# A change to a kernel

A Trainium2 kernel in raw Bass. Each change is traced through the code before it is run; then its result is given, and at the end why.

## The inputs

From the reference program:

~~~python
D_MODEL = 1024
BATCH = 1
SEQ = 512
DEPTH = 2
CHUNK = 64
N_META = 16
Q_BLOCK = 128
N_MIXERS = 3
NEG_INF = -1e30
REL_BUCKETS = 32
REL_MAX_DIST = 128
REL_HEADS = 16
D_FF = 2816
A_HEADS = 8
A_HD = 64
A_VD = 2 * A_HD
B_HEADS = 16
B_Q_RANK = 256
B_KV_RANK = 256
B_VD = 64
IDX_HEADS = 8
IDX_DIM = 64
TOPK_MAX = 256
C_Q_HEADS = 16
C_KV_HEADS = 2
C_GROUP = C_Q_HEADS // C_KV_HEADS
C_HD = 64
WINDOW = 128
WINDOW_CHUNKS = -(-WINDOW // CHUNK)
C_BEHIND = WINDOW_CHUNKS * CHUNK
DEPTH_2 = 1
HEAD_DIM = 64
ATTN_PATTERNS = ((128, 1), (512, 4), (2048, 16))
N_PATTERNS = 3
HEADS_PER_PATTERN = 4
N_ATTN_HEADS = N_PATTERNS * HEADS_PER_PATTERN
ATTN_WIDTH = N_ATTN_HEADS * HEAD_DIM
ATTN_OUT_WIDTH = HEADS_PER_PATTERN * HEAD_DIM
N_KEYS = ATTN_PATTERNS[0][0] // ATTN_PATTERNS[0][1] + 1
REL_MAX_DIST_2 = 2048
SSM_GROUP = 16
SSM_STATE = 64
SSM_WIDTH = 512
SSM_GROUPS = SSM_WIDTH // SSM_GROUP
DT_MIN = 1e-3
DT_MAX = 1e-1
MEM_LEN = 256
XATTN_HEADS = 4
XATTN_HEAD_DIM = 128
def setup_inputs(seed=0):
    out = dict(first_inputs(seed))
    for name, value in second_inputs(seed + 1).items():
        if name != "x":
            out[name + "_2"] = value
    return out
def setup_inputs(seed=0):
    import zlib
    import numpy as np
    out = dict(_drawn_inputs(seed))
    spreads = {}
    factors = {'a_lambda': 3.415,
     'b_q_norm': 8.0,
     'ffn1_norm_2': 8.0,
     'mix_norm_2': 8.0,
     'ssm_a_re_2': 64.0,
     'ssm_a_im_2': 35.472,
     'ssm_log_dt_2': 41.12,
     'ssm_b_re_2': 52.808,
     'ssm_b_im_2': 50.616,
     'ssm_c_re_2': 51.896,
     'ssm_c_im_2': 50.04,
     'mem_norm_2': 8.0,
     'ffn2_norm_2': 24.288,
     'final_norm_2': 7.944,
     'rel_table_2': 3.618}
    for name, (base, spread) in spreads.items():
        noise = np.random.default_rng([zlib.crc32(name.encode()), seed]).standard_normal(out[name].shape)
        drawn = base * np.exp(spread * noise) if base else spread * noise
        out[name] = __import__('jax').numpy.asarray(drawn.astype(out[name].dtype))
    for name, factor in factors.items():
        out[name] = (out[name] * factor).astype(out[name].dtype)
    return out
~~~

## The kernel

This version passes the check below. Parts that the changes do not touch are left out, as marked.

~~~python
import math
from contextlib import ExitStack
import numpy as np
import concourse.bass as bass
from concourse import mybir
F32 = mybir.dt.float32
F32R = mybir.dt.float32r
I32 = mybir.dt.int32
ALU = mybir.AluOpType
ACT = mybir.ActivationFunctionType
AX = mybir.AxisListType
P = 128
D = 1024
KC = D // P
META = 16
SEQ = 512
# ... lines 17 to 24 left out
B_HEADS = 16
# ... lines 26 to 44 left out
STAGE_SEMS = {
# ... lines 46 to 48 left out
    "a_": (
        "c_in c_bw c_dot c_exp w0 w1 w2 w3 rounded split sq_a nsum varied tok_mm tok_root tok_on proj_mm ev_q ev_v "
        "summed h_var rooted qk_on v_turn v_nat scored logits expd weighed turned pt_there "
        "pv_mm o_sq o_sum o_root o_on m_scored m_logits m_expd m_weighed m_turned m_pt m_pv m_sq m_sum m_root "
        "m_on oh ol_p ol_d hm lm added"),
    "fb_": FFN_SEMS,
    "b_": (
        "c_bw uq0 uq1 uq2 uv_there"),
    "bl_": (
        "there_g there_i there_cq there_kv there_q sq_a sq_d summed rooted normed idx_mm cq_mm kv_mm took "
# ... lines 59 to 65 stand in the diff
        "c_in w0 w1 w2 w3 rounded split x_hi x_lo sq_a summed rooted normed chunk_mm u_ready b_wid c_wid b_turned "
        "c_turned b_taken c_taken shape tn0 tn1 rotated bu_mm scanned y_mm y_pre gated"),
    "d_": (
        "c_bd c_mem w0 w1 w2 w3 rounded split m_hi m_lo m_sq m_part m_mm m_root m_on proj_mm ev_a "
        "ev_d v_turn v_there scored logits expd weighed turned pt_there pv_mm took x_scored x_max x_exp "
        "x_weighed x_turned x_pt x_pv x_took"),
    "g_": (
        "w0 w1 w2 f1 f2 f3 t0 t1 rounded split s_hi s_lo mm gated used merged m_hi m_lo o_mm added"),
# ... lines 74 to 80 left out
def build(nc, x_t, meta_t, mem_t, bias_onehot, dil_onehot, rel_bias, dil_table, gains, wi, wo, w_out,
          a_qkv, a_lambda, a_qk_gain, a_subln, b_in, b_idx, b_uq, b_qidx, b_uv, b_gains,
          s_u, s_a, s_b, s_c, s_d, d_qkv, x_qkv, gate_w, merge_w, out):
    top = ExitStack()
    with top:
        def sb(ctx, name, shape, dt=F32):
            return ctx.enter_context(nc.sbuf_tensor(name, shape, dt))
        armed = {}
        def arm(pool, *tags):
            for tag in tags:
                hold = ExitStack()
# ... lines 92 to 96 left out
        def sems(ctx, tag):
            hold, got = armed.pop(tag)
            ctx.callback(hold.close)
            return got
# ... lines 101 to 104 left out
        acc = top.enter_context(nc.psum_tensor("acc", [P, 8, 512], F32))
# ... lines 106 to 131 left out
        with ExitStack() as st:
# ... lines 133 to 138 left out
            loaded, filled, vec_mm, vec_ev, zeroed, moved = sems(st, "c_")
# ... lines 140 to 205 left out
        def ffn_stage(tag, at, n, parts, following, beside=(), ahead=None, held=None, onward=None):
# ... lines 207 to 210 left out
            UP, DN = KC * 2 * P, HF * P
            LOADS, SLOT_LOADS = FC + 2 * KC, HF + KC
            FIRST = (4, 2)
            EXTRA = sum(FIRST) - 2
            last_part = len(parts) - 1
            with ExitStack() as st:
# ... lines 217 to 233 left out
                (w0, w1, f0, f1, f2, f3, f4, f5, rounded, split, x_hi, x_lo, squared, sq_on, summed, rooted, up_mm,
                 up_free, up_gate, up_silu, up_prod, g_hi, g_lo, dn_mm, dn_h) = sems(st, tag)
# ... lines 236 to 245 left out
                def piece(b, j):
                    w_ = UP // FIRST[b]
                    return slice(j * w_, (j + 1) * w_)
# ... lines 249 to 252 left out
                with nc.Block() as block:
# ... lines 254 to 302 left out
                    def _(pe):
# ... lines 304 to 306 left out
                        def up_step(p, b, a, k):
                            wv, lv = weights_of(b)
                            for x, part in ((wv, xh), (wv, xl), (lv, xh)):
                                for q, (t0, w) in enumerate(pieces):
                                    last = pe.matmul(acc[:, up_base(p, b) + 2 * a + q, 0:w], x[:, k, a, :],
                                                     part[:, k, t0:t0 + w],
                                                     start=k == 0 and part is xh and x is wv,
                                                     stop=k == KC - 1 and x is lv)
# ... lines 315 to 343 left out
                        for p in range(len(parts)):
# ... lines 345 to 355 left out
                            with pe.Fori(0, KC // 2) as i:
                                for u in range(2):
                                    pe.wait_ge(dn_h, 1 + KC * p + 2 * i + u)
                                    for b in range(2):
# ... lines 360 to 362 left out
                                        for f in range(HF):
                                            fs = slice(f * P, f * P + P)
                                            for x, part in ((wh, gh), (wh, gl), (wl, gh)):
                                                for q, (t0, w) in enumerate(pieces):
                                                    last = pe.matmul(
                                                        acc[:, down_base(p) + 2 * u + q, 0:w], x[:, b, fs],
                                                        part[:, b * HF + f, t0:t0 + w],
                                                        start=b == 0 and f == 0 and x is wh and part is gh,
                                                        stop=b == 1 and f == HF - 1 and x is wl)
# ... lines 372 to 470 left out
                    def _(dve):
                        def split_weights(b, n_, done):
                            dve.wait_ge(rounded, done)
                            dve.tensor_tensor(wl[:, b, 0:n_], raw[:, b, 0:n_], wh[:, b, 0:n_].bitcast(F32),
                                              ALU.subtract).then_inc(split, 1)
                        def split_piece(b, j):
                            dve.wait_ge(rounded, piece_done(b, j))
                            dve.tensor_tensor(wl[:, b, piece(b, j)], piece_of_raw(b, j),
                                              wh[:, b, piece(b, j)].bitcast(F32), ALU.subtract).then_inc(split, 1)
                        def rest_of_x(p, k):
                            dve.wait_ge(x_hi, 1 + KC * p + k + 1)
                            dve.scalar_tensor_tensor(xl[:, k, :], h[:, k, at:at + n], gain[:, parts[p][1], k:k + 1],
                                                     xh[:, k, :].bitcast(F32), ALU.mult,
                                                     ALU.subtract).then_inc(x_lo, 1)
# ... lines 485 to 494 left out
                        def chunk(p, i, b, size):
# ... lines 496 to 508 left out
                            dve.tensor_tensor(gl[:, gf, :].rearrange("p a c -> p (a c)"), prod[:, :],
                                              gh[:, gf, :].rearrange("p a c -> p (a c)").bitcast(F32),
                                              ALU.subtract).then_inc(g_lo, 1)
                            dve.drain()
                        def rest_of_onward_x(k):
                            dve.wait_ge(x_hi, 1 + KC * len(parts) + k + 1)
                            dve.scalar_tensor_tensor(xl[:, k, :], h[:, k, at:at + n], gain[:, onward.gain, k:k + 1],
                                                     xh[:, k, :].bitcast(F32), ALU.mult,
                                                     ALU.subtract).then_inc(x_lo, 1)
                        def rest_of_onward_weights(j):
                            dve.wait_ge(rounded, loads_done(last_part, FC + 2 * KC - 1) + j + 1)
                            cols = slice(j * KC * P, (j + 1) * KC * P)
                            dve.tensor_tensor(wl[:, 0, cols], raw[:, 0, cols], wh[:, 0, cols].bitcast(F32),
                                              ALU.subtract).then_inc(split, 1)
# ... lines 523 to 593 left out
        def diff_stage(held):
# ... lines 595 to 598 left out
            with ExitStack() as st:
# ... lines 600 to 632 left out
                (c_in, c_bw, c_dot, c_exp, w0, w1, w2, w3, rounded, split, sq_a, nsum, varied, tok_mm, tok_root, tok_on, proj_mm,
                 ev_q, ev_v, summed, h_var, rooted, qk_on, v_turn, v_nat, scored, logits, expd, weighed,
                 turned, pt_there, pv_mm, o_sq, o_sum, o_root, o_on, m_scored, m_logits, m_expd, m_weighed, m_turned,
                 m_pt, m_pv, m_sq, m_sum, m_root, m_on, oh, ol_p, ol_d, hm, lm, added) = sems(st, "a_")
# ... lines 637 to 656 left out
                with nc.Block() as block:
                    @block.sync
                    def _(sp):
                        def weights(c):
# ... lines 661 to 670 left out
                        for c in range(RING, RING + MADE):
                            weights(c)
                        load_bias(sp, bw, c_bw)
                        for c in range(RING + MADE, NW):
                            sp.wait_ge(split, made(c - RING))
                            weights(c)
                        fetch_first(sp, 1)
                    @block.gpsimd
                    def _(pool):
                        def split_weights(c):
                            pool.wait_ge(rounded, made(c))
                            pool.tensor_tensor(wl[:, c % RING, :], raw[:, c % RING, :],
                                               wh[:, c % RING, :].bitcast(F32), ALU.subtract).then_inc(split, 1)
                        for c in range(MADE, HD3 + RING):
                            split_weights(c)
                        for k in range(BY_POOL):
                            pool.wait_ge(oh, 1 + k + 1)
                            pool.tensor_tensor(xl[:, k, META:], o[:, k, META:], xh[:, k, META:].bitcast(F32),
                                               ALU.subtract).then_inc(ol_p, 1)
# ... lines 690 to 693 left out
                    def _(pe):
                        def product(c, b, to):
                            a, n = pieces[b]
                            for k in range(KC):
                                ks = slice(k * P, k * P + P)
                                for x, part in ((wh, xh), (wh, xl), (wl, xh)):
                                    last = pe.matmul(to, x[:, c % RING, ks], part[:, k, a:a + n],
                                                     start=k == 0 and x is wh and part is xh,
# ... lines 702 to 729 left out
                        def scores(n, t):
# ... lines 731 to 733 left out
                            def one(m, to, at, first, end):
                                ms = slice(64 * m, 64 * m + 64)
# ... lines 736 to 743 left out
                        def turn(n, t):
# ... lines 745 to 753 left out
                            last.then_inc(turned, 1)
                        def outputs(n):
# ... lines 756 to 760 left out
                            last.then_inc(pv_mm, 1)
# ... lines 762 to 814 left out
                        def out_part(c, b, heads):
                            a, n = pieces[b]
                            for k in heads:
# ... lines 818 to 821 left out
                                ks = slice(k * P, k * P + P)
                                for x, part in ((wh, xh), (wh, xl), (wl, xh)):
                                    last = pe.matmul(acc[:, 2 * (c % 4) + b, 0:n], x[:, (HD3 + c) % RING, ks],
                                                     part[:, k, a:a + n], start=k == 0 and x is wh and part is xh,
                                                     stop=k == KC - 1 and x is wl)
# ... lines 827 to 836 left out
                        for m in range(2):
                            for hd in range(A_HEADS):
                                ms = slice(64 * m, 64 * m + 64)
# ... lines 840 to 854 left out
                        for hd in range(A_HEADS):
                            hs = slice(hd * META, (hd + 1) * META)
# ... lines 857 to 862 left out
                        for hd in range(A_HEADS):
                            hs = slice(hd * META, (hd + 1) * META)
# ... lines 865 to 898 left out
                    def _(act):
# ... lines 900 to 931 left out
                        def exps(n, t):
# ... lines 933 to 937 left out
                            last.then_inc(expd, 1)
                        def spread(n, t):
                            act.wait_ge(turned, 1 + step(n, t))
                            if n:
                                act.wait_ge(pv_mm, 1 + n)
# ... lines 943 to 947 left out
                        def take_output(n):
                            act.wait_ge(pv_mm, 1 + n + 1)
# ... lines 950 to 1026 left out
                    def _(dve):
# ... lines 1028 to 1048 left out
                        def weigh(n, t):
                            s, keys = t % 2, META + t * P
                            dve.wait_ge(expd, 1 + step(n, t))
# ... lines 1052 to 1054 left out
                            if step(n, t) > 2:
                                dve.wait_ge(turned, 1 + step(n, t) - 2)
# ... lines 1057 to 1085 left out
                        def rest_of_output(k):
                            dve.wait_ge(oh, 1 + k + 1)
                            dve.tensor_tensor(xl[:, k, META:], o[:, k, META:], xh[:, k, META:].bitcast(F32),
                                              ALU.subtract).then_inc(ol_d, 1)
# ... lines 1090 to 1102 left out
                        dve.scalar_tensor_tensor(nlam[:, :], lam_exp[:, 1:2], -LAMBDA_INIT, lam_exp[:, 0:1],
                                                 ALU.add, ALU.subtract)
# ... lines 1105 to 1109 left out
                        for n in range(A_HEADS):
# ... lines 1111 to 1115 left out
                            if not ahead:
# ... lines 1117 to 1124 left out
                                dve.tensor_tensor(lgm[:, :, :, :], lgm[:, :, :, :], mxm[:, :, :].unsqueeze(3).to_broadcast(
                                    [META, 2, A_HEADS, META]), ALU.subtract).then_inc(m_logits, 1)
# ... lines 1127 to 1159 left out
                        dve.tensor_tensor(xl[:, :, 0:META], o[:, :, 0:META], xh[:, :, 0:META].bitcast(F32),
                                          ALU.subtract).then_inc(lm, 1)
# ... lines 1162 to 1180 left out
        def dsa_stage():
            with ExitStack() as st:
                mix = sb(st, "b_mix", [P, KC, SEQ])
                bw = sb(st, "b_bw", [P, HEADS, TOK])
                ckv = sb(st, "b_ckv", [P, 2, TOK])
                vals = sb(st, "b_vals", [P, QT, B_HEADS * 64])
                valm = sb(st, "b_valm", [META, B_HEADS * 64])
# ... lines 1188 to 1192 left out
                uv = mix[:, 0:4, :].rearrange("p k t -> p (k t)").rearrange("p (h n) -> p h n", h=B_HEADS)
                c_bw, uq0, uq1, uq2, uv_there = sems(st, "b_")
                uq_there = [uq0, uq1, uq2]
                with ExitStack() as s2:
                    latents(s2, ckv, g_lat, widx, eps_q, uv, bw, c_bw, early, uq_there, uv_there)
                with ExitStack() as s2:
                    latent_heads(s2, ckv, vals, valm, g_lat, widx, eps_q, mb, mix, uv, bw, c_bw, early, uq_there, uv_there)
        def latents(st, ckv, g_lat, widx, eps_q, uv, bw, c_bw, early, uq_there, uv_there):
# ... lines 1201 to 1213 left out
            (there_g, there_i, there_cq, there_kv, there_q, sq_a, sq_d, summed, rooted, normed, idx_mm, cq_mm,
             kv_mm, took, gained, kidx_sum, q_sums, kv_sum, kidx_root, q_mean, q_root, kv_root, weighed, kidx_on, ckv_on,
             qidx_mm) = sems(st, "bl_")
# ... lines 1217 to 1222 left out
            with nc.Block() as block:
# ... lines 1224 to 1326 left out
                def _(dve):
# ... lines 1328 to 1351 left out
                    dve.reciprocal(s_q[:, :], s_q[:, :])
                    dve.tensor_scalar(eps_q[:, :], mean_q[:, :], EPS, None, ALU.mult)
                    dve.drain()
                    dve.scalar_tensor_tensor(
                        widx[:, :, :], acc[:, 4, 64:64 + QT * IDX_HEADS].rearrange("p (i h) -> p i h", i=QT),
# ... lines 1357 to 1363 stand in the diff
            nmx = sb(st, "l_nmx", [P, 8])
            den = sb(st, "l_den", [P, 8])
            rden = sb(st, "l_rden", [P, 8])
            qidx, kidx, act_r, sq, sq_sum, qn, w_uq = early_parts(early)
            WIDTHS = [keys for _, _, keys, _ in REAL_TILES]
            LG_HEAD = sum(WIDTHS)
            PT_AT = 2 * LG_HEAD
            PTM_AT = PT_AT + 2 * QT * SEQ
            WO_AT = EARLY - 2 * KC * P
            pt = early[:, PT_AT:PTM_AT].rearrange("p (u j q) -> p u j q", u=2, j=QT)
# ... lines 1374 to 1380 stand in the diff
            NT = len(REAL_TILES)
            STEPS_ = [(hd, t) for hd in range(B_HEADS) for t in range(NT)]
            LAST = len(STEPS_)
            jobs, of_tile = [], []
# ... lines 1385 to 1400 left out
            OUT_BANK = (0, 1)
# ... lines 1402 to 1406 left out
            with nc.Block() as block:
                @block.sync
                def _(sp):
                    for hd in range(3, B_HEADS):
                        sp.wait_ge(q_mm, 1 + hd - 2)
                        sp.dma_start(w_uq[:, hd % 3, :], b_uq[hd]).then_inc(uq_there[hd % 3], 16)
# ... lines 1413 to 1419 stand in the diff
                def _(pool):
                    for hd in range(B_HEADS):
                        pool.wait_ge(squared, 1 + hd + 1)
                        if hd >= 2:
# ... lines 1424 to 1429 stand in the diff
                    def query(hd):
                        wv = w_uq[:, hd % 3, :].rearrange("p (k c) -> p k c", k=2)
                        pe.wait_ge(uq_there[hd % 3], 1 + 16 * (hd // 3 + 1))
                        if hd >= 2:
# ... lines 1434 to 1439 left out
                    def sums(hd):
                        pe.wait_ge(added_sq, 1 + hd + 1)
                        for t in range(NT):
                            last = pe.matmul(acc[:, 7, B_HEADS * t + hd:B_HEADS * t + hd + 1], sq_sum[:, hd % 2, t * P:(t + 1) * P],
                                             ones[:, 0:1], start=True, stop=True)
                        last.then_inc(ssq_mm, 1)
                    def index_scores(n):
                        i, hd, a, b = jobs[n]
                        hs = slice(64 * (hd % 2), 64 * (hd % 2) + 64)
# ... lines 1449 to 1462 left out
                    def scores(g):
                        hd, t = STEPS_[g]
                        _, q0, keys, _ = REAL_TILES[t]
                        for a in range(0, keys, BANK):
                            b = min(keys, a + BANK)
                            for r in range(2):
                                last = pe.matmul(flat[:, BANK * t + a:BANK * t + b],
                                                 q_all[:, 2 * hd + r, q0 - META:q0 - META + P], ckv[:, r, a:b],
                                                 start=r == 0, stop=r == 1)
                        last.then_inc(scored, 1)
                    def turn(g):
                        hd, t = STEPS_[g]
                        pe.wait_ge(weights, 1 + g + 1)
                        if g >= 2:
                            pe.wait_ge(pt_ready, 1 + g - 1)
                        if t == NT - 1 and hd:
                            pe.wait_ge(mixed, 1 + hd)
# ... lines 1480 to 1485 left out
                        last.then_inc(turned, 1)
                    def outputs(hd):
                        u = hd % 2
                        hs = slice(hd * 64, hd * 64 + 64)
                        pe.wait_ge(pt_ready, 1 + NT * (hd + 1))
# ... lines 1491 to 1494 left out
                        last.then_inc(pv_mm, 1)
                    for hd in range(B_HEADS):
# ... lines 1497 to 1505 left out
                    sums(B_HEADS - 1)
                    pe.wait_ge(q_ev, 1 + B_HEADS)
# ... lines 1508 to 1512 left out
                    for g in range(LAST):
                        hd, t = STEPS_[g]
                        turn(g)
                        if g + NT < LAST:
                            scores(g + NT)
                        if t == 0 and hd:
# ... lines 1519 to 1532 stand in the diff
                    def relu(n):
                        _, _, a, b = jobs[n]
                        act.wait_ge(i_mm, 1 + n + 1)
                        if n >= 4:
# ... lines 1537 to 1539 left out
                    def take_query(hd):
# ... lines 1541 to 1545 left out
                        for r in range(2):
                            last = act.activation(q_all[:, 2 * hd + r, :], acc[:, b0 + r, :], ACT.Copy,
                                                  scale=g_lat[:, 2, r:r + 1])
                        last.then_inc(q_ev, 1)
                    def take_values(n):
                        j, half = v_jobs[n]
                        cols = slice(512 * half, 512 * half + 512)
# ... lines 1553 to 1557 left out
                    def exps(g):
                        lg = lg_of(g)
                        act.wait_ge(logits, 1 + g + 1)
                        act.activation(lg, lg, ACT.Exp, scale=-1.0, bias=nmx[:, g % 8:g % 8 + 1],
                                       accum_out=den[:, g % 8:g % 8 + 1]).then_inc(expd, 1)
                    def spread(g):
                        hd, t = STEPS_[g]
                        u, bank = hd % 2, T_BANK[g % 2]
                        qs = slice(t * P, (t + 1) * P)
                        act.wait_ge(turned, 1 + g + 1)
                        if t == 0 and hd >= 2:
                            act.wait_ge(pv_mm, 1 + hd - 1)
                        act.activation(pt[:, u, 0:t + 1, qs], acc[:, bank, 0:(t + 1) * P].rearrange("p (j c) -> p j c", c=P),
                                       ACT.Copy)
                        src = acc[0:META, bank, (t + 1) * P:(t + 2) * P] if t < NT - 1 else acc[0:META, O_BANK, 0:P]
                        act.activation(ptm[0:META, u, qs], src, ACT.Copy).then_inc(pt_ready, 1)
                    def store(hd):
                        u = hd % 2
# ... lines 1576 to 1581 stand in the diff
                        take_query(hd)
                    for n in range(VALUES_FIRST):
                        take_values(n)
                    act.wait_ge(u_mean, 2)
                    act.activation(rq[:, :, :], mean_u[:, :, :], ACT.Sqrt).then_inc(u_root, 1)
# ... lines 1587 to 1590 left out
                        exps(g)
                    for g in range(LAST):
                        hd, t = STEPS_[g]
                        spread(g)
                        if t == 1 and hd:
# ... lines 1596 to 1602 stand in the diff
                        keys = WIDTHS[i]
                        score = mb[:, i, 0:keys]
                        dve.wait_ge(relued, 1 + n + 1)
                        if hd == 0:
                            dve.tensor_scalar(mb[:, i, a:b], act_r[:, n % 4, 0:b - a], widx[:, i, 0:1], None,
# ... lines 1608 to 1625 left out
                    dve.wait_ge(ssq_mm, 1 + B_HEADS)
                    dve.scalar_tensor_tensor(
                        mean_u[:, :, :], acc[:, 7, 0:NT * B_HEADS].rearrange("p (t h) -> p t h", t=NT),
                        1.0 / RANK, eps_q[:, :].unsqueeze(2).to_broadcast([P, NT, B_HEADS]),
# ... lines 1630 to 1644 left out
                    def weigh(g):
                        lg = lg_of(g)
                        s = g % 8
                        dve.wait_ge(expd, 1 + g + 1)
                        dve.reciprocal(rden[:, s:s + 1], den[:, s:s + 1])
                        dve.drain()
                        dve.tensor_scalar(lg, lg, rden[:, s:s + 1], None, ALU.mult).then_inc(weights, 1)
                    logit(0)
                    for g in range(1, LAST):
# ... lines 1654 to 1659 stand in the diff
                                          ALU.add).then_inc(o_added, 1)
        MIX_RING, READY = 4, 3
        def mixer_stage(tables):
            with ExitStack() as st:
# ... lines 1664 to 1666 left out
                with ExitStack() as s1:
# ... lines 1668 to 1673 left out
                    with ExitStack() as s2:
                        scan_stage(s2, xn, xh, xl, ring, yg, tables)
                    with ExitStack() as s2:
                        heads_stage(s2, xn, xh, xl, ring, yg, at_, xa)
                out_stage(yg, at_, xa)
        class RotationTables:
# ... lines 1680 to 1685 left out
            def __init__(self, st):
# ... lines 1687 to 1692 left out
                self.loaded, = sems(st, "t_")
# ... lines 1694 to 1697 left out
            def work(self, pool):
# ... lines 1699 to 1703 left out
                def ts(to, x, s1, op1, s2=None, op2=ALU.bypass):
                    if s2 is None:
# ... lines 1706 to 1712 left out
                def rounded(to, x, times):
                    ts(to, x, times, ALU.mult)
                    ts(to, to, self.ROUND, ALU.add)
                    ts(to, to, self.ROUND, ALU.subtract)
# ... lines 1717 to 1767 left out
                def double(table, n, room):
# ... lines 1769 to 1771 left out
                    for r, x, y, op in ((0, 0, 1, ALU.subtract), (1, 1, 0, ALU.add)):
# ... lines 1773 to 1786 left out
                for k in range(self.LEVELS):
# ... lines 1788 to 1794 left out
                    if k < self.LEVELS - 1:
                        squares()
                        tt(RE, PR, PI, ALU.mult)
                        tt(PR, T0, T1, ALU.subtract)
                        ts(PI, RE, 2.0, ALU.mult)
                        unit()
            def store_turns(self, pool):
# ... lines 1802 to 1805 left out
                for s in range(SC):
                    for r, x, y, op in ((0, 0, 1, ALU.subtract), (1, 1, 0, ALU.add)):
                        for half in range(2):
                            rows = slice(half * HALF, (half + 1) * HALF)
# ... lines 1810 to 1820 left out
                            cols = slice(half * HALF * self.FINE, (half + 1) * HALF * self.FINE)
# ... lines 1822 to 1825 left out
        def scan_stage(st, xn, xh, xl, ring, yg, tables):
# ... lines 1827 to 1854 left out
            (c_in, w0, w1, w2, w3, rounded, split, x_hi, x_lo, sq_a, summed, rooted, normed, chunk_mm, u_ready, b_wid,
             c_wid, b_turned, c_turned, b_taken, c_taken, shape, tn0, tn1, rotated, bu_mm, scanned, y_mm, y_pre,
             gated) = sems(st, "s_")
# ... lines 1858 to 1860 left out
            with nc.Block() as block:
                @block.sync
                def _(sp):
                    def weights(j):
# ... lines 1865 to 1882 left out
                    weights(0)
                    weights(1)
# ... lines 1885 to 1888 left out
                    for j in range(2, RING):
                        weights(j)
                    for s in range(2):
                        load_turns(s)
                    for j in range(RING, NW):
                        sp.wait_ge(split, 1 + j - RING + 1)
                        weights(j)
# ... lines 1896 to 1900 left out
                def _(pool):
# ... lines 1902 to 1908 left out
                    for j in range(NW):
                        pool.wait_ge(rounded, 1 + j + 1)
                        pool.tensor_tensor(wl[:, j % RING, :], raw[:, j % RING, :],
                                           wh[:, j % RING, :].bitcast(F32), ALU.subtract).then_inc(split, 1)
                    arm(pool, "d_")
                @block.tensor
                def _(pe):
                    def product(j, to):
                        pe.wait_ge(split, 1 + j + 1)
                        for k in range(KC):
                            ks = slice(k * P, (k + 1) * P)
                            for x, part_ in ((wh, xh), (wh, xl), (wl, xh)):
                                last = pe.matmul(to, x[:, j % RING, ks], part_[:, k, :],
                                                 start=k == 0 and x is wh and part_ is xh,
                                                 stop=k == KC - 1 and x is wl)
                        last.then_inc(chunk_mm, 1)
                    def paired(j0):
                        pe.wait_ge(split, 1 + j0 + 2)
                        for k in range(KC):
                            pe.wait_ge(x_lo, 1 + k + 1)
                            ks = slice(k * P, (k + 1) * P)
                            for j in (j0, j0 + 1):
                                for x, part_ in ((wh, xh), (wh, xl), (wl, xh)):
                                    last = pe.matmul(acc[:, j, :], x[:, j % RING, ks], part_[:, k, :],
                                                     start=k == 0 and x is wh and part_ is xh,
                                                     stop=k == KC - 1 and x is wl)
# ... lines 1935 to 1963 left out
                    def inputs(s):
                        c, j = s // 4, s % 4
                        js = slice(32 * j, 32 * j + 32)
# ... lines 1967 to 2026 left out
                def _(dve):
# ... lines 2028 to 2030 left out
                    def ts(to, x, s1, op1, s2=None, op2=ALU.bypass):
                        if s2 is None:
# ... lines 2033 to 2036 left out
                    def numbers():
# ... lines 2038 to 2042 left out
                        ts(NR, NR, 1.0, ALU.subtract)
# ... lines 2044 to 2051 left out
                        tt(C_IM, T2, T3, ALU.subtract)
# ... lines 2053 to 2056 left out
                        for r, op in ((0, ALU.subtract), (1, ALU.add)):
# ... lines 2058 to 2064 left out
                    def rest_of_x(k):
                        dve.wait_ge(x_hi, 1 + k + 1)
                        dve.tensor_tensor(xl[:, k, :], xn[:, k, :], xh[:, k, :].bitcast(F32),
                                          ALU.subtract).then_inc(x_lo, 1)
# ... lines 2069 to 2089 left out
                    for s in range(SC):
# ... lines 2091 to 2102 left out
                        dve.tensor_tensor(im, im, part[:, 0, :], ALU.subtract)
# ... lines 2104 to 2116 left out
                        dve.tensor_tensor(xs[:, j, 0, :], re, part[:, 3, :], ALU.subtract)
# ... lines 2118 to 2130 left out
        def heads_stage(st, xn, xh, xl, ring, yg, at_, xa):
# ... lines 2132 to 2185 left out
            (c_bd, c_mem, w0, w1, w2, w3, rounded, split, m_hi, m_lo, m_sq, m_part, m_mm, m_root, m_on,
             proj_mm, ev_a, ev_d, v_turn, v_there, scored, logits, expd, weighed, turned, pt_there, pv_mm, took,
             x_scored, x_max, x_exp, x_weighed, x_turned, x_pt, x_pv, x_took) = sems(st, "d_")
# ... lines 2189 to 2198 left out
            with nc.Block() as block:
                @block.sync
                def _(sp):
                    def weights(j):
# ... lines 2203 to 2219 left out
                    for j in range(READY, READY + RING):
                        weights(j)
# ... lines 2222 to 2230 left out
                    for j in range(READY + RING, len(chunks)):
                        sp.wait_ge(split, split_done(j - RING))
                        weights(j)
                @block.gpsimd
                def _(pool):
                    for j in range(READY, len(chunks)):
                        pool.wait_ge(rounded, 1 + j - READY + 1)
                        pool.tensor_tensor(wl[:, j % RING, :], raw[:, j % RING, :],
                                           wh[:, j % RING, :].bitcast(F32), ALU.subtract).then_inc(split, 1)
                    arm(pool, "g_")
                @block.tensor
                def _(pe):
                    def product(j, to, hi, lo):
                        for k in range(KC):
                            ks = slice(k * P, k * P + P)
                            for x, part in ((wh, hi), (wh, lo), (wl, hi)):
                                last = pe.matmul(to, x[:, j % RING, ks], part[:, k, :],
                                                 start=k == 0 and x is wh and part is hi,
                                                 stop=k == KC - 1 and x is wl)
# ... lines 2250 to 2280 left out
                    def scores(n, c):
# ... lines 2282 to 2286 left out
                        cs = slice(c * P, (c + 1) * P)
# ... lines 2288 to 2292 left out
                    def turn(n, c):
# ... lines 2294 to 2300 left out
                        last.then_inc(turned, 1)
                    def outputs(n, c):
# ... lines 2303 to 2311 left out
                        pe.matmul(to, v2[:, n // 2, c, 64 * (n % 2):64 * (n % 2) + 64], pt[:, 5, :],
                                  start=False, stop=True).then_inc(pv_mm, 1)
# ... lines 2314 to 2404 left out
                def _(act):
# ... lines 2406 to 2439 left out
                    def exps(n, c):
                        s = c % 2
                        act.wait_ge(logits, 1 + step(n, c) + 1)
                        act.activation(lg[:, s, :], lg[:, s, :], ACT.Exp, scale=-1.0, bias=nmx[:, s:s + 1],
                                       accum_out=den[:, s:s + 1]).then_inc(expd, 1)
                    def spread(n, c):
                        act.wait_ge(turned, 1 + step(n, c) + 1)
                        if n or c:
                            act.wait_ge(pv_mm, 1 + step(n, c))
# ... lines 2449 to 2526 left out
                def _(dve):
# ... lines 2528 to 2556 left out
                    def weigh(n, c):
                        s = c % 2
                        dve.wait_ge(expd, 1 + step(n, c) + 1)
# ... lines 2560 to 2562 left out
                    def give(n):
                        dve.wait_ge(pv_mm, 1 + step(n, 3) + 1)
# ... lines 2565 to 2630 left out
        def out_stage(yg, at_, xa):
# ... lines 2632 to 2636 left out
            with ExitStack() as st:
# ... lines 2638 to 2648 left out
                (w0, w1, w2, f1, f2, f3, t0, t1, rounded, split, s_hi, s_lo, mm, gated, used, merged, m_hi, m_lo, o_mm, added) = sems(st, "g_")
# ... lines 2650 to 2656 left out
                with nc.Block() as block:
                    @block.sync
                    def _(sp):
                        def weights(j):
# ... lines 2661 to 2683 left out
                    def _(pool):
                        for g in range(NG):
                            gs = part_of_first(g)
                            pool.wait_ge(rounded, 1 + g + 1)
                            pool.tensor_tensor(wl[:, 0, gs], raw[:, 0, gs], wh[:, 0, gs].bitcast(F32),
                                               ALU.subtract).then_inc(split, 1)
                        for j in range(1, NW):
                            s, w_ = j % RING, width(j)
                            pool.wait_ge(rounded, 1 + EXTRA + j + 1)
                            pool.tensor_tensor(wl[:, s, 0:w_], raw[:, s, 0:w_], wh[:, s, 0:w_].bitcast(F32),
                                               ALU.subtract).then_inc(split, 1)
                        arm(pool, "ff_")
                    @block.tensor
                    def _(pe):
                        def merge(c):
# ... lines 2699 to 2701 left out
                            for g, (name, n) in enumerate(GROUPS_):
# ... lines 2703 to 2708 left out
                                for k in range(n):
                                    if c == 0:
                                        pe.wait_ge(s_lo, 1 + base + k + 1)
                                    ks = slice(at0 + k * P, at0 + (k + 1) * P)
# ... lines 2713 to 2720 left out
                        for c in range(KC):
# ... lines 2722 to 2727 left out
                            for k in range(KC):
                                if c == 0:
                                    pe.wait_ge(m_lo, 1 + k + 1)
                                ks = slice(k * P, (k + 1) * P)
# ... lines 2732 to 2735 left out
                            last.then_inc(o_mm, 1)
                    @block.scalar
                    def _(act):
# ... lines 2739 to 2772 left out
                        for j in range(KC + RING, NW):
                            act.wait_ge(o_mm, 1 + j - KC - RING + 1)
                            round_weights(j)
                    @block.vector
                    def _(dve):
                        def rest_of_sources(name):
                            src, n, base = PARTS[name]
                            for k in range(n):
                                dve.wait_ge(s_hi, 1 + base + k + 1)
                                dve.tensor_tensor(sl[:, base + k, :], src[:, k, :], sh[:, base + k, :].bitcast(F32),
                                                  ALU.subtract).then_inc(s_lo, 1)
                        def rest_of_merged(c):
                            dve.wait_ge(m_hi, 1 + c + 1)
                            dve.tensor_tensor(ml[:, c, :], m[:, c % 2, :], mh[:, c, :].bitcast(F32),
                                              ALU.subtract).then_inc(m_lo, 1)
# ... lines 2788 to 2808 left out
                        for c in range(KC):
                            dve.wait_ge(o_mm, 1 + c + 1)
# ... lines 2811 to 2828 left out
        with ExitStack() as st:
# ... lines 2830 to 2833 left out
            squared, summed, rooted, normed, done = sems(st, "fin_")
# ... lines 2835 to 2932 left out
    st = lambda v: v.reshape(SC, P).T
# ... lines 2934 to 2940 left out
    for hd in range(SLOTS):
# ... lines 2942 to 2977 left out
~~~

## The check

Each version is built for the chip and then run in the instruction-level simulator with its race detector on. The run must end, and the outputs must be finite and agree with the reference within bounds. A version can fail by a data race, a semaphore race, a deadlock, NaN or inf, wrong values, a read of memory that it has not written, or a refusal by the build. The simulator fills memory that was never written with NaN and refuses most reads of bytes that still belong to an earlier tile.

## Change 1, to the kernel above

~~~diff
--- before.py
+++ after.py
@@ -59,7 +59,7 @@
         "gained kidx_sum q_sums kv_sum kidx_root q_mean q_root kv_root weighed kidx_on ckv_on qidx_mm"),
     "l_": (
         "q_mm q_ev squared added_sq ssq_mm i_mm relued i_added v_mm v_ev u_mean u_root scored logits expd "
-        "weights turned pt_ready pv_mm mixed wo0 wo1 o_mm o_added"),
+        "weights turned pt_ready pv_mm mixed wo0 wo1 o_mm o_added wo_round wo_rest mix_hi mix_lo"),
     "fd_": FFN_SEMS,
     "t_": "loaded",
     "s_": (
@@ -1357,7 +1357,14 @@
                         IDX_HEADS ** -0.5, s_q[:, :].unsqueeze(2).to_broadcast([P, QT, IDX_HEADS]),
                         ALU.mult, ALU.mult).then_inc(weighed, 1)
         def latent_heads(st, ckv, vals, valm, g_lat, widx, eps_q, mb, mix, uv, bw, c_bw, early, uq_there, uv_there):
-            q_all = sb(st, "l_q_all", [P, 2 * B_HEADS, SEQ])
+            with ExitStack() as of_queries:
+                q_all = sb(of_queries, "l_q_all", [P, 2 * B_HEADS, SEQ])
+            late = sb(st, "l_late", [P, 2 * B_HEADS, SEQ], F32R)
+            mix_h = [late[:, 4 * c, :] for c in range(KC)]
+            mix_l = [late[:, 4 * c + 1, :] for c in range(KC)]
+            wo_h, wo_l = ([late[:, 8 * n + r:8 * n + r + 2, :].rearrange("p a t -> p (a t)") for n in range(4)]
+                          for r in (2, 6))
+            ROUND_AT = {5: 0, 9: 1, 12: 2}
             top8 = sb(st, "l_top8", [P, 8])
             mean_u = sb(st, "l_mean_u", [P, QT, B_HEADS])
             rq = sb(st, "l_rq", [P, QT, B_HEADS])
@@ -1374,7 +1381,8 @@
             ptm = early[:, PTM_AT:PTM_AT + 2 * SEQ].rearrange("p (u q) -> p u q", u=2)
             w_o = early[:, WO_AT:EARLY].rearrange("p (s n) -> p s n", s=2)
             (q_mm, q_ev, squared, added_sq, ssq_mm, i_mm, relued, i_added, v_mm, v_ev, u_mean, u_root, scored, logits,
-             expd, weights, turned, pt_ready, pv_mm, mixed, wo0, wo1, o_mm, o_added) = sems(st, "l_")
+             expd, weights, turned, pt_ready, pv_mm, mixed, wo0, wo1, o_mm, o_added,
+             wo_round, wo_rest, mix_hi, mix_lo) = sems(st, "l_")
             wo_there = [wo0, wo1]
             flat = acc[:, :, :].rearrange("p b c -> p (b c)")
             BANK = 512
@@ -1413,7 +1421,7 @@
                     sp.wait_ge(ssq_mm, 1 + B_HEADS)
                     for c in range(KC):
                         if c >= 2:
-                            sp.wait_ge(o_mm, 1 + c - 1)
+                            sp.wait_ge(wo_rest, 1 + c - 1)
                         sp.dma_start(w_o[:, c % 2, :], w_out[1, c]).then_inc(wo_there[c % 2], 16)
                     fetch_first(sp, 3)
                 @block.gpsimd
@@ -1424,6 +1432,21 @@
                             pool.wait_ge(ssq_mm, 1 + hd - 1)
                         pool.tensor_tensor(sq_sum[:, hd % 2, :], sq[:, hd % 2, 0, :], sq[:, hd % 2, 1, :],
                                            ALU.add).then_inc(added_sq, 1)
+                    def weight_rest(c):
+                        pool.wait_ge(wo_round, 1 + c + 1)
+                        pool.tensor_tensor(wo_l[c % 4], w_o[:, c % 2, :], wo_h[c % 4].bitcast(F32),
+                                           ALU.subtract).then_inc(wo_rest, 1)
+                    def mix_rest(c):
+                        pool.wait_ge(mix_hi, 1 + c + 1)
+                        pool.tensor_tensor(mix_l[c], mix[:, c, :], mix_h[c].bitcast(F32),
+                                           ALU.subtract).then_inc(mix_lo, 1)
+                    for hd in range(B_HEADS - 2):
+                        if hd in ROUND_AT:
+                            weight_rest(ROUND_AT[hd])
+                        if hd % 2:
+                            mix_rest(hd // 2)
+                    for c in range(len(ROUND_AT), KC):
+                        weight_rest(c)
                     arm(pool, "fd_", "t_")
                 @block.tensor
                 def _(pe):
@@ -1519,14 +1542,17 @@
                             outputs(hd - 1)
                     outputs(B_HEADS - 1)
                     for c in range(KC):
-                        pe.wait_ge(wo_there[c % 2], 1 + 16 * (c // 2 + 1))
+                        pe.wait_ge(wo_rest, 1 + c + 1)
                         if c >= 2:
                             pe.wait_ge(o_added, 1 + c - 1)
                         for k in range(KC):
                             if c == 0:
-                                pe.wait_ge(mixed, 1 + 2 * (k + 1))
-                            last = pe.matmul(acc[:, OUT_BANK[c % 2], :], w_o[:, c % 2, k * P:(k + 1) * P], mix[:, k, :],
-                                             start=k == 0, stop=k == KC - 1)
+                                pe.wait_ge(mix_lo, 1 + k + 1)
+                            ks = slice(k * P, (k + 1) * P)
+                            for w_, m_ in ((wo_h, mix_h), (wo_h, mix_l), (wo_l, mix_h)):
+                                last = pe.matmul(acc[:, OUT_BANK[c % 2], :], w_[c % 4][:, ks], m_[k],
+                                                 start=k == 0 and w_ is wo_h and m_ is mix_h,
+                                                 stop=k == KC - 1 and w_ is wo_l)
                         last.then_inc(o_mm, 1)
                 @block.scalar
                 def _(act):
@@ -1576,6 +1602,14 @@
                         act.wait_ge(pv_mm, 1 + hd + 1)
                         act.activation(mix[64 * u:64 * u + 64, hd // 2, :], acc[0:64, O_BANK, :], ACT.Copy
                                        ).then_inc(mixed, 1)
+                        if u:
+                            act.wait_ge(mixed, 1 + hd + 1)
+                            act.activation(mix_h[hd // 2], mix[:, hd // 2, :], ACT.Copy).then_inc(mix_hi, 1)
+                    def round_out(c):
+                        act.wait_ge(wo_there[c % 2], 1 + 16 * (c // 2 + 1))
+                        if c >= 4:
+                            act.wait_ge(o_mm, 1 + c - 3)
+                        act.activation(wo_h[c % 4], w_o[:, c % 2, :], ACT.Copy).then_inc(wo_round, 1)
                     for hd in range(B_HEADS):
                         for n in range(*INDEX_AT.get(hd, (0, 0))):
                             relu(n)
@@ -1596,7 +1630,11 @@
                             store(hd - 1)
                         if g + 3 < LAST:
                             exps(g + 3)
+                        if t == 2 and hd in ROUND_AT:
+                            round_out(ROUND_AT[hd])
                     store(B_HEADS - 1)
+                    for c in range(len(ROUND_AT), KC):
+                        round_out(c)
                 @block.vector
                 def _(dve):
                     for n, (i, hd, a, b) in enumerate(jobs):
@@ -1654,6 +1692,9 @@
                         logit(g)
                         weigh(g - 1)
                     weigh(LAST - 1)
+                    dve.wait_ge(mix_hi, 1 + KC)
+                    dve.tensor_tensor(mix_l[KC - 1], mix[:, KC - 1, :], mix_h[KC - 1].bitcast(F32),
+                                      ALU.subtract).then_inc(mix_lo, 1)
                     for c in range(KC):
                         dve.wait_ge(o_mm, 1 + c + 1)
                         dve.tensor_tensor(h[:, c, META:], acc[:, OUT_BANK[c % 2], :], h[:, c, META:],
~~~

### Trace

1. Hunks in order.
 - `STAGE_SEMS["l_"]` gains `wo_round wo_rest mix_hi mix_lo`.
 - `q_all` moves into an `ExitStack` closed at once. `late` (F32R, `[P, 32, 512]`) is opened next, with views `mix_h`, `mix_l`, `wo_h`, `wo_l` and the table `ROUND_AT`.
 - The unpacking of `sems(st, "l_")` gains the four names.
 - SP waits on `wo_rest` in place of `o_mm` before it refills `w_o`.
 - Pool gains `weight_rest` and `mix_rest`.
 - PE waits on `wo_rest` and `mix_lo`, and runs three F32R products into `OUT_BANK`.
 - ACT rounds `mix` in `store`, gains `round_out`, and places its calls.
 - DVE takes the rest of chunk 7 and increments `mix_lo`.

2. Names and shapes. The tuple adds four names to 24, in the order of the string. `wo_h` takes rows `8 * n + 2` and `8 * n + 3`, and `wo_l` rows `8 * n + 6` and `8 * n + 7`. Each is 2 × 512 = 1024 columns, the width of `w_o[:, c % 2, :]`. The last is n = 3: rows 26, 27 and 30, 31, inside 32. `mix_h` reaches row 28 and `mix_l` row 29. No two views share a row. Both tensors are 32 × 512 × 4 = 64 KiB per partition, so if `late` takes the released bytes there is no growth.

3. Does `late` overwrite queries still to be read? `scores(g)` reads rows `2 * hd` and `2 * hd + 1`. So chunk c of `mix` lies on head 2c, `wo_h[n]` on head 4n + 1, and `wo_l[n]` on head 4n + 3.
 - For c = 0, `store(1)` waits `pv_mm` ≥ 3, which `outputs(1)` gives long after the scores of head 0. The Trainium skill's TensorE page states that matmuls start and complete in program order, so those reads are over.
 - At hd = 5, t = 2, `round_out(0)` writes head 1, and `weight_rest(0)` then writes head 3. PE is by then working on scores of heads 5 and 6.
 - At hd = 9 the heads are 5 and 7; at hd = 12 they are 9 and 11.
 - Slot 3, heads 13 and 15, is first written after `store(B_HEADS - 1)`.
 `act.wait_ge(turned, 1 + g + 1)` in `spread`, ahead of each `round_out`, closes this.

4. The weight ring. For c = 0, the DMA lands, ACT waits `wo_there[0]` ≥ 17 and increments `wo_round` to 2. Pool waits for 2 and raises `wo_rest` to 2. SP for c = 2 waits `wo_rest` ≥ 2, so both readers of slot 0 are done. For c = 4, ACT waits `o_mm` ≥ 2, which is the product of c = 0, before it writes `wo_h[0]`; pool follows it through `wo_round`. For c = 7 ACT waits `o_mm` ≥ 5, the product of c = 3. All increments of `wo_rest` come from pool in one order, and PE waits `1 + c + 1`. The ring closes.

5. Can the new order on pool deadlock? Pool runs `mix_rest(0)`, `mix_rest(1)`, then `weight_rest(0)` and `mix_rest(2)` at hd = 5, `mix_rest(3)` at 7, `weight_rest(1)` and `mix_rest(4)` at 9, `mix_rest(5)` at 11, `weight_rest(2)` at 12, and `mix_rest(6)` at 13. ACT produces `mix_hi` for head 5 at hd = 6, after `round_out(0)` at hd = 5; the orders agree. The DMA of c = 2 needs only `weight_rest(0)`, and that of c = 3 `weight_rest(1)`. At the tail `round_out(4)` needs the product of c = 0, which needs all of `mix_lo`; none of its producers waits for `round_out(4)`. No cycle appears.

6. Operands. Pool's new operands are `w_o`, `mix` and `late`, all in SBUF, so the rule against PSUM on GpSimd is kept. The PE operands are both F32R, with 512 moving columns in one bank. `start` is true only for k = 0 with high by high, and `stop` only for k = 7 with `wo_l`. The second half of `mix` is drained by `act.wait_ge(mixed, 1 + hd + 1)` before the rounding copy reads it.

7. Who increments `mix_lo`? Pool's loop is `range(B_HEADS - 2)`, so odd hd run from 1 to 13 and give c = 0 to 6: seven increments. DVE gives the eighth:
 `dve.wait_ge(mix_hi, 1 + KC)` and then `.then_inc(mix_lo, 1)`.
 The total is 1 + 8 = 9, as the last wait needs. But PE counts them one at a time: `pe.wait_ge(mix_lo, 1 + k + 1)`. Is DVE's increment ordered after pool's seventh?

8. DVE's wait shows that ACT has finished eight roundings. It shows nothing of pool, which waits on the same semaphore as an independent reader. Take k = 6: the wait is for 8. On the intended path pool has added seven. On another, pool has added six (value 7), is held before `mix_rest(6)`, and DVE's increment makes 8. PE then goes on to read `mix_l[6]`, which pool has yet to write. For k = 0 likewise, the value 2 can come from either engine as far as DVE's own wait goes.

9. Does some other chain put pool's `mix_rest(6)` before DVE? It would have to pass through ACT, PE or SP before the eighth `mix_hi`.
 - ACT's last dependence on pool before `store(15)` is `round_out(2)` at hd = 12: its DMA waited `wo_rest` ≥ 2, which is `weight_rest(0)`.
 - SP's DMA of c = 3 waits `weight_rest(1)`, at pool's hd = 9, and `round_out(3)` comes only after `store(15)`.
 - PE's first wait on pool in the output loop is `wo_rest` ≥ 2, again `weight_rest(0)`.
 - Pool's `added_sq` work is over before its loop of rests begins.
 None reaches `mix_rest(6)`. Pool's earlier `weight_rest(0)` does order `mix_rest(0)` and `mix_rest(1)` before it, so the low waits are better guarded; from `mix_rest(2)` on, the shown chain stops. The suspicion stands.

10. PE's reads end with k = 7, which waits for 9 and so for every increment; the values would probably be right under usual timing, pool being far ahead. The missing order is nonetheless real: the engines are independent processors synchronized only by semaphores, as the Trainium skill's architecture page states. The wait for 8 can be met by two different increments, and the read of `mix_l[6]` is unordered as a consequence.

11. Weighing. Reuse of the query bytes, the weight ring, the operands and progress all close on printed lines. The one fault is `mix_lo`, raised by pool and DVE without an order between them while PE reads intermediate counts. The ambiguous wait is met before the unordered read that follows it, so the forecast is a semaphore race.

Verdict before the run: it fails with a semaphore race (chance of passing: 9 in 100).

### Result

The version failed with a semaphore race.

~~~text
SemaphoreRace: DVE (I-10634) increments semaphore 123:l_mix_lo from 8 to 9 and is not ordered after PE (I-8889)'s wait for it >= 4, which can be met by Pool (I-7898) (incremented it to 4) and also by this update: on hardware the wait may pass after either.
~~~

## Trying a fix

Steps 7 to 9 found this: `l_mix_lo` from 8 to 9 is DVE's chunk 7, and PE's wait for 4 is k = 2, met by Pool's `mix_rest(2)`, where step 9's chain stops. The repair tried here orders DVE's increment after Pool's seventh, so DVE waits for 8.

~~~diff
--- before.py
+++ after.py
@@ -1694,4 +1694,5 @@
                     weigh(LAST - 1)
                     dve.wait_ge(mix_hi, 1 + KC)
+                    dve.wait_ge(mix_lo, KC)
                     dve.tensor_tensor(mix_l[KC - 1], mix[:, KC - 1, :], mix_h[KC - 1].bitcast(F32),
                                       ALU.subtract).then_inc(mix_lo, 1)
~~~

Pool's seven increments bring `mix_lo` from 1 to 8, so DVE's increment now follows every increment that PE's waits for 2 to 8 count, and only the wait for 9 needs it. Pool's `mix_rest(6)` waits for ACT's `store(13)` and for nothing that DVE does afterwards, so no cycle appears. No other printed semaphore of the change has two incrementing engines. What remains is a second fault that the first hid, in the bytes of `late` or in left-out lines. Chance of passing: 85 in 100.

The patched version passed the check.

The run confirms that ordering DVE's increment behind Pool's seventh removes the race, in the simulator; the patched version was not run on a chip. The patch cures the fault and keeps the whole change. It gives up one overlap: DVE's subtraction for chunk 7, and not just its increment, now waits for `mix_rest(6)`. No other printed place shows the same slip.

## Why change 1 failed

The message reports a breach of this rule: where one engine's increment meets a wait, another engine's increment that could also meet it must be ordered after that wait, or after the increments that the wait counted. The patch supplies the second order.

Before the change PE waited on `mixed`, which ACT alone raises, so each count had one meaning.

A chip can be harmed: the Trainium skill's overview says engines synchronize only through semaphores, so with Pool late PE could multiply stale bytes in `mix_l[2]` (not run).

The trace in hindsight. Steps 7 to 9 decided it: two producers of `mix_lo`, a DVE wait that says nothing about Pool from `mix_rest(2)` on, and a search for another chain. Step 9's "from `mix_rest(2)` on, the shown chain stops" gives the message's wait exactly. Step 8 worked its example at k = 6, a wait for 8, which is exposed in the same way. Step 8's "It shows nothing of pool" is too wide, since `mix_hi` carries `weight_rest(0)`, and with it `mix_rest(0)` and `mix_rest(1)`, to DVE; its remark that for k = 0 the value 2 can come from either engine is false for the same reason. Step 9 corrects both. Step 3's "scores of heads 5 and 6" is also off: `scores(g + NT)` follows `turn(g)`, so the scores of head 5 are over by then; its conclusion stands. The result settles the missing order; the pass of the patched version bears out, in the simulator only, the closings of steps 3 to 6.

To carry over. When a change splits the producers of a counted semaphore between two engines and the consumer waits at intermediate counts, check that each increment is ordered after every lower wait it could satisfy, or after the increments which that wait counted; a shared upstream semaphore does not order the two producers.
